# A change to a kernel

A Trainium2 kernel in Tile for eight cores. Each change is traced through the code before it is run; then its result is given, and at the end why.

## The inputs

From the reference program:

~~~python
D_MODEL = 1024
BATCH = 1
SEQ = 1024
DEPTH = 1
PLE_DIM = 256
D_RNN = 1280
RNN_BLOCKS = 10
RNN_BLOCK_W = D_RNN // RNN_BLOCKS
CONV_W = 4
LRU_C = 8.0
HEAD_DIM = 128
HEADS_PER_GROUP = 4
ATTN_PATTERNS = ((128, 1), (512, 4), (2048, 16))
N_GROUPS = len(ATTN_PATTERNS)
ATT_W = HEADS_PER_GROUP * HEAD_DIM
QKV_W = N_GROUPS * 3 * ATT_W
N_BRANCH = 2
N_IN = 2 * D_RNN + QKV_W + ATT_W + N_BRANCH * D_MODEL
ROPE_THETA = 10000.0
EPS = 1e-6
OFF_Z_RNN = D_RNN
OFF_QKV = 2 * D_RNN
OFF_Z_ATT = OFF_QKV + QKV_W
OFF_GATES = OFF_Z_ATT + ATT_W
kernel_name = "hybrid_rglru_dilated_attn_block"
_drawn_inputs = setup_float32
def setup_float32(seed: int = 0) -> dict:
    key = jax.random.key(0)
    ks = jax.random.split(key, 24)
    f32 = jnp.float32
    def nrm(k, shape, scale):
        return jax.random.normal(k, shape, f32) * scale
    u = jax.random.uniform(ks[9], (DEPTH, D_RNN), f32, minval=0.9, maxval=0.999)
    return {
        "x": nrm(ks[0], (BATCH, SEQ, D_MODEL), 1.0),
        "p": nrm(ks[1], (DEPTH, BATCH, SEQ, PLE_DIM), 1.0),
        "norm_mix": 1.0 + nrm(ks[2], (DEPTH, D_MODEL), 0.02),
        "w_in": nrm(ks[3], (DEPTH, D_MODEL, N_IN), D_MODEL ** -0.5),
        "b_in": nrm(ks[4], (DEPTH, N_IN), 0.01),
        "conv_w": nrm(ks[5], (DEPTH, CONV_W, D_RNN), CONV_W ** -0.5),
        "conv_b": nrm(ks[6], (DEPTH, D_RNN), 0.01),
        "w_rg_a": nrm(ks[7], (DEPTH, RNN_BLOCKS, RNN_BLOCK_W, RNN_BLOCK_W), RNN_BLOCK_W ** -0.5),
        "b_rg_a": nrm(ks[8], (DEPTH, D_RNN), 0.01),
        "w_rg_x": nrm(ks[10], (DEPTH, RNN_BLOCKS, RNN_BLOCK_W, RNN_BLOCK_W), RNN_BLOCK_W ** -0.5),
        "b_rg_x": nrm(ks[11], (DEPTH, D_RNN), 0.01),
        "lru_lambda": jnp.log(u) - jnp.log1p(-u),
        "q_norm": 1.0 + nrm(ks[12], (DEPTH, N_GROUPS, HEAD_DIM), 0.02),
        "k_norm": 1.0 + nrm(ks[13], (DEPTH, N_GROUPS, HEAD_DIM), 0.02),
        "w_o_rnn": nrm(ks[14], (DEPTH, D_RNN, D_MODEL), D_RNN ** -0.5),
        "w_o_att": nrm(ks[15], (DEPTH, ATT_W, D_MODEL), ATT_W ** -0.5),
        "w_out": nrm(ks[16], (DEPTH, D_MODEL, D_MODEL), D_MODEL ** -0.5),
        "norm_ple": 1.0 + nrm(ks[17], (DEPTH, D_MODEL), 0.02),
        "w_ple_gate": nrm(ks[18], (DEPTH, D_MODEL, D_MODEL), D_MODEL ** -0.5),
        "b_ple_gate": nrm(ks[19], (DEPTH, D_MODEL), 0.01),
        "w_ple": nrm(ks[20], (DEPTH, PLE_DIM, D_MODEL), PLE_DIM ** -0.5),
    }
def setup_float32(seed=0):
    import zlib
    import numpy as np
    out = dict(_drawn_inputs(seed))
    spreads = {}
    factors = {'norm_mix': 8.0,
     'b_in': 8.0,
     'conv_b': 24.238,
     'b_rg_a': 64.0,
     'b_rg_x': 64.0,
     'q_norm': 8.0,
     'k_norm': 8.0,
     'norm_ple': 64.0,
     'b_ple_gate': 64.0,
     'p': 3.089,
     'w_ple_gate': 4.625,
     'w_ple': 3.092}
    for name, (base, spread) in spreads.items():
        noise = np.random.default_rng([zlib.crc32(name.encode()), seed]).standard_normal(out[name].shape)
        drawn = base * np.exp(spread * noise) if base else spread * noise
        out[name] = __import__('jax').numpy.asarray(drawn.astype(out[name].dtype))
    for name, factor in factors.items():
        out[name] = (out[name] * factor).astype(out[name].dtype)
    return out
def setup_inputs():
    return {k: jnp.asarray(v).astype(jnp.bfloat16) for k, v in setup_float32(0).items()}
~~~

## The kernel

This version passes the check below. Parts that the changes do not touch are left out, as marked.

~~~python
import numpy as np
import ml_dtypes
from concourse import mybir, bass
from concourse.libnrt import CoreAddress, get_dma_mask_from_physical
from concourse.replica_groups import logical_to_physical_core_id
BF = mybir.dt.bfloat16
FH = mybir.dt.float16
F32 = mybir.dt.float32
ALU = mybir.AluOpType
ACTF = mybir.ActivationFunctionType
AX = mybir.AxisListType
GROUP = [list(range(8))]
OFF_QKV = 2560
OFF_ZA = OFF_QKV + 4608
OFF_G = OFF_ZA + 512
NEG = -1e30
SCALE = 128.0 ** -0.5
EPS = 1e-6
def input_shard_spec():
    return {"p": (None, None, ("core_a", "core_b", "hbm"), None)}
def _tables():
    bf = ml_dtypes.bfloat16
# ... lines 23 to 53 left out
    for c in range(8):
        h = c // 2
        A = [c, 8, 9, 10 + c, 18, 19]
# ... lines 57 to 83 left out
def chip_of(arm):
    me = arm.logical % 8
    return me, [logical_to_physical_core_id(arm.logical - me + r, arm.node_id_4) for r in range(8)]
def kernel(tc, ins, outs):
    with tc.manual_schedule(engines={mybir.EngineType.Activation, mybir.EngineType.PE, mybir.EngineType.DVE}):
        _body(tc, ins, outs)
def _body(tc, ins, outs):
# ... lines 91 to 105 left out
    def table(i):
        act.add_instruction(mybir.InstLoadActFuncSet(name=nc.get_next_instruction_name(), act_func_set_id=i, ins=[], outs=[]))
    EXP_TANH, LN_EXP = 0, 6
    with tc.tile_pool(name="main", bufs=1) as P, \
            tc.tile_pool(name="psum", bufs=6, space=bass.MemoryType.PSUM) as PS, \
            tc.tile_pool(name="psum2", bufs=2, space=bass.MemoryType.PSUM) as PS2:
        def wt(name, shape=(128, 1024), dt=BF):
            return P.tile(list(shape), dt, name=name, tag="w2k", bufs=28)
        def bank(dt=F32):
            return PS.tile([128, 512 if dt == F32 else 1024], dt, name="bank", tag="bank")
        idt = P.tile([128, 2, 128], FH, name="idt")
        act.dma_start(out=idt[:], in_=idt_d[:, 0:2, :])
        ident, perm = idt[:, 0], idt[:, 1]
        nm8 = P.tile([8, 128], BF, name="nm8")
        act.dma_start(out=nm8[:], in_=ins["norm_mix"][0].rearrange("(r c) -> r c", c=128))
        onesb = P.tile([128, 128], BF, name="onesb")
        pool.memset(onesb[:], 1.0)
        pA = P.tile([128, 128], BF, name="pA")
        pB = P.tile([128, 128], BF, name="pB")
        pool.memset(pA[:], 0.0)
        pool.memset(pB[:], 0.0)
        epsb = P.tile([128, 2], F32, name="epsb")
# ... lines 128 to 130 left out
        sel = P.tile([128, 2, 64], BF, name="sel")
        table(LN_EXP)
        xs = []
        xr_d = x.rearrange("(u two) d -> two u d", two=2)
        def wcols(name, col):
            t = wt(name)
            nc.sync.dma_start(out=t[:].rearrange("p (k n) -> p k n", k=8), in_=w_in[:, :, bass.ds(col, 128)])
            return t[:].rearrange("p (k n) -> p k n", k=8)
        def wqkv(g, j):
            return wcols(f"w_{g}_{j}", OFF_QKV + g * 1536 + j * 512 + hh * 128)
        W = {}
        def load_x(t):
            xt = wt(f"x{t}")
            src = xr_d[bass.ds(s if t < 4 else so, 1), 128 * (t % 4):128 * (t % 4) + 128, :]
            nc.sync.dma_start(out=xt[:], in_=src.rearrange("o u d -> u (o d)"))
            xs.append(xt)
# ... lines 147 to 160 left out
        pool.dma_start(out=pB[40:43, :], in_=ins["q_norm"][0])
        pool.dma_start(out=pB[43:46, :], in_=ins["k_norm"][0])
        cc = P.tile([128, 20], F32, name="cc")
        act.dma_start(out=cc[:], in_=cc_d[bass.ds(pid, 1)].rearrange("o p a -> p (o a)"))
        cs = P.tile([128, 2, 1024], FH, name="cs")
        nc.sync.dma_start(out=cs[:], in_=cs_d[bass.ds(s, 1)].rearrange("o p a b -> p (o a) b"))
        W[0, 2] = wqkv(0, 2)
        rg = P.tile([128, 3, 2, 128], BF, name="rg")
# ... lines 169 to 172 left out
        w_xe = P.tile([128, 8, 256], BF, name="w_xe")
        nc.sync.dma_start(out=w_xe[:], in_=w_in[:, :, 1024:1280])
        bv = P.tile([1, 3, 128], BF, name="bv")
# ... lines 176 to 182 left out
        mk = P.tile([128, 2048], BF, name="mk")
        nc.sync.dma_start(out=mk[:], in_=mk_d[bass.ds(s, 1)].rearrange("o p a -> p (o a)"))
        w_zm = wcols("w_zm", 1280 + pid * 128)
        w_ze = P.tile([128, 8, 256], BF, name="w_ze")
        nc.sync.dma_start(out=w_ze[:], in_=w_in[:, :, 2304:2560])
        w_g = [wcols(f"w_g{j}", OFF_G + 1024 * j + pid * 128) for j in range(2)]
        def t1k(name, dt=FH):
            return P.tile([128, 512], dt, name=name, tag="t_" + name, bufs=2)
        def r4(name):
            return P.tile([128, 1024], F32, name=name, tag="r4", bufs=5)
        def r2(name):
            return P.tile([128, 1028], FH, name=name, tag="r2", bufs=7)
        nmx = P.tile([128, 8], F32, name="nmx")
        pc = P.tile([128, 64], F32, name="pc")
        ph = P.tile([128, 64], F32, name="ph")
        hnT = P.tile([128, 8, 1026], FH, name="hnT", tag="hnT")
        dve.memset(hnT[:, :, 0:2], 0.0)
        ssq = P.tile([128, 8], F32, name="ssq")
        rst = P.tile([128, 8], F32, name="rst")
        xns = {}
        def square(t, eng):
            junk = P.tile([128, 2560], FH, name="junk", tag="S", bufs=2)
            if eng is act:
                act.activation(junk[:, 0:1024], xs[t][:], ACTF.Square, accum_out=ssq[:, t:t + 1])
            else:
                dve.scalar_tensor_tensor(out=junk[:, 0:1024], in0=xs[t][:], scalar=1.0, in1=xs[t][:],
                                         op0=ALU.mult, op1=ALU.mult, accum_out=ssq[:, t:t + 1])
        def rstd_pair(t0):
            act.activation(rst[:, t0:t0 + 2], ssq[:, t0:t0 + 2], ACTF.Ln, scale=1.0 / 1024, bias=epsb[:, 0:1])
            act.activation(rst[:, t0:t0 + 2], rst[:, t0:t0 + 2], ACTF.Exp, scale=-0.5)
        def normed(t):
            xn = P.tile([128, 1024], FH, name="xn", tag="w2k", bufs=28)
            dve.tensor_scalar(out=xn[:], in0=xs[t][:], scalar1=rst[:, t:t + 1], scalar2=None, op0=ALU.mult)
            xns[t] = xn
        def evac_hn(k, half, src):
            dst = hnT[:, k, 2 + 512 * half:2 + 512 * half + 512]
            if k % 2 == 0:
                dve.tensor_scalar(out=dst, in0=src, scalar1=nmx[:, k:k + 1], scalar2=None, op0=ALU.mult)
            else:
                act.activation(dst, src, ACTF.Copy, scale=nmx[:, k:k + 1])
        def transposes(half):
            for k in range(8):
                ps = bank(FH)
                for t in range(4):
                    pe.transpose(ps[:, 128 * t:128 * t + 128], xns[4 * half + t][:, 128 * k:128 * k + 128], ident)
                evac_hn(k, half, ps[:, 0:512])
        own = [hnT[:, k, 2:514] for k in range(8)]
        oth = [hnT[:, k, 514:1026] for k in range(8)]
        def proj(w, rhs, n=512):
            ps = bank()
            for k in range(8):
                pe.matmul(ps[:, 0:n], lhsT=w[:, k, :], rhs=rhs[k], start=(k == 0), stop=(k == 7))
            return ps
        warm = PS2.tile([128, 512], F32, name="po", tag="po")
        for i in range(72):
            pe.matmul(warm[:, 0:128], lhsT=onesb[:], rhs=onesb[:], start=True, stop=True)
        ident8 = P.tile([8, 8], BF, name="ident8")
        dve.tensor_copy(out=ident8[:], in_=ident[0:8, 0:8])
        ps = bank(BF)
        pe.transpose(ps[:, 0:8], nm8[:], ident8[:])
        dve.tensor_copy(out=nmx[:], in_=ps[:, 0:8])
        tbk = [bank(FH) for j in range(4)]
        def tile_transposes(t):
            normed(t)
            for k in range(8):
                o = 512 * (k % 2) + 128 * t
                pe.transpose(tbk[k // 2][:, o:o + 128], xns[t][:, 128 * k:128 * k + 128], ident)
        for t0 in (0, 2):
            square(t0, act)
            square(t0 + 1, act)
            rstd_pair(t0)
            tile_transposes(t0)
            tile_transposes(t0 + 1)
        for k in range(8):
            evac_hn(k, 0, tbk[k // 2][:, 512 * (k % 2):512 * (k % 2) + 512])
        ps = bank()
        pe.matmul(ps[:, 0:64], lhsT=pA[:], rhs=sel[:, 0, :], start=True, stop=False)
        pe.matmul(ps[:, 0:64], lhsT=pB[:], rhs=sel[:, 1, :], start=False, stop=True)
        dve.tensor_copy(out=pc[:], in_=ps[:, 0:64])
        dve.tensor_scalar(out=ph[:], in0=pc[:], scalar1=0.5, scalar2=None, op0=ALU.mult)
        xr = r2("xr")
        dve.memset(xr[:, 0:3], 0.0)
        def x_main(off, rhs):
            ps = proj(w_xm, rhs)
            act.activation(xr[:, bass.ds(off + 3, 512, 2)], ps[:], ACTF.Identity, bias=pc[:, 0:1])
        Ko = P.tile([128, 512], FH, name="K0o")
        Kt = {0: P.tile([128, 512], FH, name="K0"), 1: P.tile([128, 512], FH, name="K1"), 2: P.tile([128, 512], FH, name="K2")}
        Qt = [P.tile([128, 512], FH, name=f"Q{g}") for g in range(3)]
        rqs = P.tile([128, 12], F32, name="rqs")
        pg = P.tile([128, 6, 128], FH, name="pg")
        def make_pg(g):
            for j in range(2):
                dve.tensor_scalar(out=pg[:, 3 * j + g], in0=perm, scalar1=pc[:, 42 + 3 * j + g:43 + 3 * j + g], scalar2=None, op0=ALU.mult)
        make_pg(0)
        class QK:
            def __init__(self, g, j, half):
                self.g, self.j, self.half = g, j, half
                c = 3 * g + j
                ps = proj(W[g, j], own if half == 0 else oth)
                self.raw = raw = t1k("raw")
                self.sq = sq = t1k("sq", BF)
                self.ta = ta = t1k("ta")
                act.activation(raw[:], ps[:], ACTF.Identity, bias=pc[:, 6 + c:7 + c])
                cos = cs[:, 0, 512 * half:512 * half + 512]
                pool.tensor_tensor(out=sq[:], in0=raw[:], in1=raw[:], op=ALU.mult)
                pool.tensor_tensor(out=ta[:], in0=raw[:], in1=cos, op=ALU.mult)
            def rot(self):
                g, j, half, raw, sq = self.g, self.j, self.half, self.raw, self.sq
                pr = self.pr = bank()
                pe.matmul(pr[:], lhsT=pg[:, 3 * j + g], rhs=raw[:], start=True, stop=True)
                pq = self.pq = bank()
                if j == 1:
                    pe.matmul(pq[:], lhsT=onesb[:], rhs=sq[:], start=True, stop=True)
                else:
                    for b in range(2):
                        for rho in range(2):
                            i = 2 * b + rho
                            pe.matmul(pq[:, i:i + 1], lhsT=sq[:, 256 * b + rho:256 * b + 256:2], rhs=onesb[:, 0:1], start=True, stop=True)
            def turn(self):
                g, j, half, ta = self.g, self.j, self.half, self.ta
                tb = t1k("tb")
                sin = cs[:, 1, 512 * half:512 * half + 512]
                dve.tensor_tensor(out=tb[:], in0=self.pr[:], in1=sin, op=ALU.mult)
                gain = pc[:, 42 + 3 * j + g:43 + 3 * j + g]
                dve.scalar_tensor_tensor(out=(ta if j == 1 else Qt[g])[:], in0=ta[:], scalar=gain, in1=tb[:], op0=ALU.mult, op1=ALU.add)
            def norm(self):
                g, half, pq = self.g, self.half, self.pq
                if self.j == 1:
                    lk = t1k("lk", F32)
                    self.rk = rk = t1k("rk")
                    act.activation(lk[:], pq[:], ACTF.Ln, scale=1.0 / 128, bias=epsb[:, 0:1])
                    act.activation(rk[:], lk[:], ACTF.Exp, scale=-0.5)
                else:
                    act.activation(rqs[:, 4 * g:4 * g + 4], pq[:, 0:4], ACTF.Ln, scale=1.0 / 128, bias=epsb[:, 0:1])
                    act.activation(rqs[:, 4 * g:4 * g + 4], rqs[:, 4 * g:4 * g + 4], ACTF.Exp, scale=-0.5)
            def key(self):
                dve.tensor_tensor(out=Kt[self.g][:, 512 * self.half:512 * self.half + 512], in0=self.ta[:], in1=self.rk[:], op=ALU.mult)
        V0 = [P.tile([128, 4, 128], FH, name=f"V0{o}") for o in range(2)]
        vb = P.tile([128, 3, 128], BF, name="vb")
        def v_bias():
            ps = bank()
            pe.matmul(ps[:, 0:384], lhsT=onesb[0:1, :], rhs=bv[0:1].rearrange("o g n -> o (g n)"), start=True, stop=True)
            dve.tensor_copy(out=vb[:].rearrange("p g n -> p (g n)"), in_=ps[:, 0:384])
        def v0(half):
            ps = bank()
            for t in range(4):
                o = 2 + 512 * half + 128 * t
                for k in range(8):
                    pe.matmul(ps[:, 128 * t:128 * t + 128], lhsT=hnT[:, k, o:o + 128], rhs=W[0, 2][:, k, :], start=(k == 0), stop=(k == 7))
            def evac():
              dve.tensor_tensor(out=V0[0][:], in0=ps[:].rearrange("p (t n) -> p t n", t=4),
                              in1=vb[:, 0:1].to_broadcast([128, 4, 128]), op=ALU.add)
            return evac
        V12 = P.tile([128, 2, 2, 2, 128], FH, name="V12")
        def v12(g):
            ps = bank()
            for nb in range(2):
                for rho in range(2):
                    o = 2 + 256 * nb + rho
                    i = 2 * nb + rho
                    for k in range(8):
                        pe.matmul(ps[:, 128 * i:128 * i + 128], lhsT=hnT[:, k, o:o + 255:2], rhs=W[g, 2][:, k, :], start=(k == 0), stop=(k == 7))
            def evac():
              dve.tensor_tensor(out=V12[:, g - 1].rearrange("p a b n -> p (a b) n"), in0=ps[:].rearrange("p (t n) -> p t n", t=4),
                              in1=vb[:, g:g + 1].to_broadcast([128, 4, 128]), op=ALU.add)
            return evac
        def zhalf(ps, n, col, zb):
            act.activation(zb, ps[:, 0:n], ACTF.Identity, scale=0.5, bias=ph[:, col:col + 1])
        x_main(s, own)
        square(4, dve)
        square(5, dve)
        rstd_pair(4)
        normed(4)
        normed(5)
        k0 = QK(0, 1, 0)
        square(6, dve)
        square(7, act)
        rstd_pair(6)
        normed(6)
        normed(7)
        q0 = QK(0, 0, 0)
        k0.rot()
        k0.turn()
        transposes(1)
        q0.rot()
        q0.turn()
# ... lines 369 to 374 left out
        hno = P.tile([128, 8, 132], FH, name="hno")
        pool.tensor_copy(out=hno[:, :, bass.ds(s, 66, 2)], in_=hnT[:, :, bass.ds(pid * 64, 66)])
        pool.tensor_copy(out=hno[:, :, bass.ds(so, 66, 2)], in_=hnT[:, :, bass.ds(pid * 64 + 512, 66)])
        v_bias()
        xc = r2("xc")
# ... lines 380 to 386 left out
        dve.scalar_tensor_tensor(out=xc[:, 0:1024], in0=xr[:, 3:1027], scalar=pc[:, 21:22], in1=ca[:], op0=ALU.mult, op1=ALU.add)
        k1 = QK(1, 1, 0)
        xre = P.tile([128, 2, 132], FH, name="xre")
        for e in range(2):
            ps = proj(w_xe[:, :, 128 * e:128 * e + 128], [hno[:, k, :] for k in range(8)], 132)
            act.activation(xre[:, e, :], ps[:, 0:132], ACTF.Identity, bias=pc[:, 1 + e:2 + e])
        dve.tensor_scalar(out=xre[:, :, 0:4], in0=xre[:, :, 0:4], scalar1=cc[:, 0:1], scalar2=None, op0=ALU.mult)
        xce = P.tile([128, 2, 128], FH, name="xce")
        ce = P.tile([128, 10, 128], F32, name="ce", tag="S", bufs=2)[:, 0:4].rearrange("p (a e) t -> p a e t", a=2)
# ... lines 396 to 408 left out
        sp = P.tile([128, 4, 3], F32, name="sp")
        act.activation(sp[:, 0], lam, ACTF.Abs)
        act.activation(sp[:, 1], sp[:, 0], ACTF.Exp, scale=-1.0)
        act.activation(sp[:, 2], sp[:, 1], ACTF.Ln, bias=1.0)
        dve.tensor_scalar(out=sp[:, 3], in0=lam, scalar1=-1.0, scalar2=0.0, op0=ALU.mult, op1=ALU.max)
        lsc = P.tile([128, 3, 3], F32, name="lsc")
        dve.tensor_tensor(out=lsc[:, 1], in0=sp[:, 2], in1=sp[:, 3], op=ALU.add)
        dve.tensor_scalar(out=lsc[:, 0], in0=lsc[:, 1], scalar1=-4.0, scalar2=None, op0=ALU.mult)
        dve.tensor_scalar(out=lsc[:, 1], in0=lsc[:, 1], scalar1=4.0, scalar2=None, op0=ALU.mult)
        v12e = v12(1)
        q1.rot()
# ... lines 420 to 433 left out
        Tre = P.tile([128, 2, 128], F32, name="Tre")
        Tie = P.tile([128, 2, 128], FH, name="Tie")
        trs = P.tile([128, 2], F32, name="trs")
        rps = {}
        for n in range(2):
            for j in range(2):
                rps[n, j] = bank()
                pe.matmul(rps[n, j][:], lhsT=rg[:, 0, j, :], rhs=xc[:, 512 * n:512 * n + 512], start=True, stop=True)
            act.activation(Tr[:, 512 * n:512 * n + 512], rps[n, 0][:], ACTF.Tanh, scale=0.5, bias=ph[:, 33:34])
            act.activation(Ti[:, 512 * n:512 * n + 512], rps[n, 1][:], ACTF.Tanh, scale=0.5, bias=ph[:, 36:37])
        for j in range(2):
            ps = bank()
            for e in range(2):
                pe.matmul(ps[:, 128 * e:128 * e + 128], lhsT=rg[:, 1 + e, j, :], rhs=xce[:, e, :], start=True, stop=True)
            for e in range(2):
                src = ps[:, 128 * e:128 * e + 128]
                bb = ph[:, 34 + 3 * j + e:35 + 3 * j + e]
                act.activation(Tre[:, e] if j == 0 else Tie[:, e], src, ACTF.Tanh, scale=0.5, bias=bb)
        v = r2("v")
        ve = P.tile([128, 2, 128], FH, name="ve")
        dve.scalar_tensor_tensor(out=v[:, 0:1024], in0=Ti[:, 0:1024], scalar=1.0, in1=xc[:, 0:1024], op0=ALU.add, op1=ALU.mult)
        for e in range(2):
            dve.tensor_scalar(out=Tre[:, e], in0=Tre[:, e], scalar1=1.0, scalar2=lsc[:, 1, 1 + e:2 + e], op0=ALU.add, op1=ALU.mult)
        dve.tensor_reduce(out=trs[:], in_=Tre[:], axis=AX.X, op=ALU.add)
        k2 = QK(2, 1, 0)
        th = r4("th")
        a = r4("a")
        a2 = r4("a2")
        act.activation(a[:], Tr[:], ACTF.Exp, scale=lsc[:, 0, 0:1], bias=lsc[:, 0, 0:1])
        act.activation(th[:], Tr[:], ACTF.Tanh, scale=lsc[:, 1, 0:1], bias=lsc[:, 1, 0:1])
        dve.scalar_tensor_tensor(out=ve[:], in0=Tie[:], scalar=1.0, in1=xce[:], op0=ALU.add, op1=ALU.mult)
        v12e = v12(2)
        v12e()
        the = P.tile([128, 2, 128], F32, name="the")
        ae = P.tile([128, 2, 128], F32, name="ae")
        a2e = P.tile([128, 2, 128], F32, name="a2e")
        car = P.tile([128, 4], F32, name="car")
        act.activation(ae[:], Tre[:], ACTF.Exp, scale=-1.0)
        act.activation(the[:], Tre[:], ACTF.Tanh)
        act.activation(car[:, 0:2], trs[:], ACTF.Exp, scale=-1.0)
        dve.tensor_tensor(out=a2e[:], in0=ae[:], in1=ae[:], op=ALU.mult)
        dve.scalar_tensor_tensor(out=a2e[:], in0=a2e[:], scalar=1.0, in1=the[:], op0=ALU.add, op1=ALU.mult)
        q2 = QK(2, 0, 0)
        pool.tensor_tensor(out=a2[:], in0=a[:], in1=a[:], op=ALU.mult)
        k2.rot()
        k2.turn()
        table(LN_EXP)
        zab, zaT = t1k("raw"), t1k("ta")
        ps_za = proj(w_za, own)
        q2.rot()
        q2.turn()
        k2.norm()
        k2.key()
        q2.norm()
        zhalf(ps_za, 512, 15, zab[:])
        mu = r2("mu")
        mue = P.tile([128, 2, 128], FH, name="mue")
        act.activation(a2e[:], a2e[:], ACTF.Ln, scale=0.25, bias=epsb[:, 1:2])
        act.activation(mue[:], a2e[:], ACTF.Exp, scale=0.5)
        dve.tensor_scalar(out=mue[:, :, 0:1], in0=mue[:, :, 0:1], scalar1=cc[:, 0:1], scalar2=cc[:, 1:2], op0=ALU.mult, op1=ALU.add)
        dve.tensor_tensor(out=ve[:], in0=ve[:], in1=mue[:], op=ALU.mult)
        he = P.tile([128, 2, 128], F32, name="he")
        for e in range(2):
            dve.tensor_tensor_scan(out=he[:, e], data0=ae[:, e], data1=ve[:, e], initial=0.0, op0=ALU.mult, op1=ALU.add)
        dve.tensor_copy(out=car[:, 2:4], in_=he[:, :, 127])
        dve.scalar_tensor_tensor(out=a2[:], in0=a2[:], scalar=1.0, in1=th[:], op0=ALU.add, op1=ALU.mult)
        cg = P.tile([128, 8, 4], F32, name="cg")
        with tc.collective(replica_groups=GROUP, shared_outs=[cg[:]], sems=1) as c1:
            inc = c1.remote_dma_broadcast_einops(cg[:], car[:], remote_sem=c1.sems[0], repeat="R p c -> S p R c")
            c1.wait_inc(c1.sems[0], inc, acquire=[cg[:]])
        hm = r2("hm")
        zat = P.tile([128, 512], FH, name="zat")
        sa = P.tile([128, 8, 64], FH, name="sa")
        ra = P.tile([128, 8, 64], FH, name="ra")
        sav = sa[:].rearrange("p c i -> p (c i)")
        class Tile4:
            def __init__(self, b, rho):
# ... lines 511 to 516 left out
                self.S = S = P.tile([128, 1280], F32, name="S", tag="S", bufs=2)
                self.m4 = m4 = P.tile([128, 8], F32, name="m4", tag="m4", bufs=4)
                qi = 2 * b + rho
                col = 0
                idx = 0
                def mm(ps, po, n, kap, g):
                    pe.matmul(ps[:, po:po + n], lhsT=Qt[g][:, qc], rhs=kap, start=True, stop=True)
                def mask(ps, n, g, m):
                    nonlocal col, idx
                    dve.tensor_tensor_reduce(out=S[:, col:col + n], in0=ps, in1=m, scale=rqs[:, 4 * g + qi:4 * g + qi + 1],
                                             scalar=-3e38, op0=ALU.add, op1=ALU.max, accum_out=m4[:, idx:idx + 1])
                    col += n
                    idx += 1
                ka = [t[:, base:base + n0] for t in (Kt[0], Ko)]
                if b == 0:
                    ps = bank()
                    for o in range(2):
                        mm(ps, n0 * o, n0, ka[o], 0)
                    mask(ps[:, 0:512], 512, 0, mk[:, 768 * rho + 128:768 * rho + 640])
                else:
                    pss = [bank(), bank()]
                    mm(pss[0], 0, 384, ka[0], 0)
                    mm(pss[1], 0, 256, ka[1][:, 128:384], 0)
                    mm(pss[1], 256, 128, ka[1][:, 0:128], 0)
                    for o in range(2):
# ... lines 542 to 551 left out
            def exp(self):
                S, m4, col = self.S, self.m4, self.col
                self.Pt = Pt = P.tile([128, 1280], FH, name="Pt", tag="Pt", bufs=3)
                act.activation(Pt[:, 0:col], S[:, 0:col], ACTF.Exp, scale=SCALE, bias=m4[:, 5:6], accum_out=m4[:, 6:7])
                dve.reciprocal(out=m4[:, 7:8], in_=m4[:, 6:7])
                self.dg = dg = P.tile([128, 128], FH, name="dg", tag="dg", bufs=2)
                dve.tensor_scalar(out=dg[:], in0=ident, scalar1=m4[:, 7:8], scalar2=None, op0=ALU.mult)
            def pt(self):
                nch = self.col // 128
                b, rho, n0, base = self.b, self.rho, self.n0, self.base
                self.PT = PT = P.tile([128, 10, 128], FH, name="PT", tag="PT", bufs=2)
                for c0 in range(0, nch, 4):
                    c1_ = min(nch, c0 + 4)
                    ps = bank()
                    for c in range(c0, c1_):
                        pe.matmul(ps[:, 128 * (c - c0):128 * (c - c0) + 128], lhsT=self.Pt[:, 128 * c:128 * c + 128], rhs=self.dg[:], start=True, stop=True)
                    dst = PT[:, c0:c1_].rearrange("p c q -> p (c q)")
                    if c0 == 4:
                        dve.tensor_copy(out=dst, in_=ps[:, 0:128 * (c1_ - c0)])
                    else:
                        act.copy(out=dst, in_=ps[:, 0:128 * (c1_ - c0)])
            def pv(self):
                nch = self.col // 128
                b, rho, n0, base = self.b, self.rho, self.n0, self.base
                vs = []
                for o in range(2):
                    for c in ((1, 2, 0) if (b, o) == (1, 1) else range(n0 // 128)):
                        vs.append(V0[o][:, base // 128 + c, :])
                for g in (1, 2):
                    for nb in range(b + 1):
                        vs.append(V12[:, g - 1, nb, rho, :])
                assert len(vs) == nch
                po = PS2.tile([128, 512], F32, name="po", tag="po")
                for c in range(nch):
                    pe.matmul(po[:, 0:128], lhsT=vs[c], rhs=self.PT[:, c, :], start=(c == 0), stop=(c == nch - 1))
                dve.tensor_tensor(out=sav[:, self.qc], in0=po[:, 0:128], in1=zat[:, self.qc], op=ALU.mult)
        zb, zT = r2("zb"), r2("zT")
        def z_main(off, rhs):
            ps = proj(w_zm, rhs)
            zhalf(ps, 512, 3, zb[:, bass.ds(off, 512, 2)])
        ze = P.tile([128, 2, 2, 128], FH, name="ze")
        snd = P.tile([128, 8, 3, 2, 64], FH, name="snd")
        rcv = P.tile([128, 8, 3, 2, 64], FH, name="rcv")
        def gate(j, off, rhs):
            ps = proj(w_g[j], rhs)
            dst = snd[:, :, 1 + j].rearrange("p c a i -> p c (a i)")[:, :, bass.ds(off * 64, 64)]
            act.activation(dst, ps[:].rearrange("p (c i) -> p c i", c=8), ACTF.Tanh, scale=0.5, bias=ph[:, 16 + j:17 + j])
        z_main(s, own)
        T0 = Tile4(0, 0)
        act.activation(a2[:], a2[:], ACTF.Ln, scale=0.25, bias=epsb[:, 1:2])
        act.activation(mu[:, 0:1024], a2[:], ACTF.Exp, scale=0.5)
        z_main(so, oth)
        T1 = Tile4(0, 1)
        dve.memset(mu[:, 0:1], 0.5)
        dve.tensor_tensor(out=v[:, 0:1024], in0=v[:, 0:1024], in1=mu[:, 0:1024], op=ALU.mult)
        dve.tensor_tensor_scan(out=hm[:, 0:1024], data0=a[:], data1=v[:, 0:1024], initial=0.0, op0=ALU.mult, op1=ALU.add)
        table(EXP_TANH)
        T0.exp()
        T1.exp()
        act.activation(zaT[:], zab[:], ACTF.Tanh)
        dve.scalar_tensor_tensor(out=zat[:], in0=zaT[:], scalar=1.0, in1=zab[:], op0=ALU.add, op1=ALU.mult)
        act.activation(zT[:, 0:1024], zb[:, 0:1024], ACTF.Tanh)
        for e in range(2):
            ps = proj(w_ze[:, :, 128 * e:128 * e + 128], [hno[:, k, 4:132] for k in range(8)], 128)
            zhalf(ps, 128, 4 + e, ze[:, 0, e])
        act.activation(ze[:, 1], ze[:, 0], ACTF.Tanh)
        gate(0, s, own)
        T0.pt()
        T2 = Tile4(1, 0)
        gate(0, so, oth)
        T0.pv()
        T1.pt()
        T2.exp()
        dve.scalar_tensor_tensor(out=zb[:, 0:1024], in0=zT[:, 0:1024], scalar=1.0, in1=zb[:, 0:1024], op0=ALU.add, op1=ALU.mult)
        T3 = Tile4(1, 1)
        gate(1, s, own)
        T1.pv()
        T3.exp()
        dve.scalar_tensor_tensor(out=ze[:, 0], in0=ze[:, 1], scalar=1.0, in1=ze[:, 0], op0=ALU.add, op1=ALU.mult)
        cp = P.tile([128, 3, 2, 8], F32, name="cp")
        for e in range(2):
            dve.tensor_tensor(out=cp[:, 0, e], in0=cg[:, :, e], in1=cc[:, 2:10], op=ALU.mult)
            dve.tensor_tensor(out=cp[:, 1, e], in0=cg[:, :, 2 + e], in1=cc[:, 2:10], op=ALU.mult)
        for e in range(2):
            dve.tensor_tensor(out=cp[:, 0, e], in0=cp[:, 0, e], in1=cc[:, 10:18], op=ALU.add)
        for e in range(2):
            dve.tensor_tensor_scan(out=cp[:, 2, e], data0=cp[:, 0, e], data1=cp[:, 1, e], initial=0.0, op0=ALU.mult, op1=ALU.add)
        for e in range(2):
            dve.tensor_tensor_scan(out=he[:, e], data0=ae[:, e], data1=ve[:, e], initial=cp[:, 2, e, 7:8], op0=ALU.mult, op1=ALU.add)
        gate(1, so, oth)
        for par in range(2):
            pool.tensor_tensor(
                out=snd[:, :, 0, par, :],
                in0=hm[:, par:1024:2].rearrange("p (c i) -> p c i", c=8),
                in1=zb[:, par:1024:2].rearrange("p (c i) -> p c i", c=8), op=ALU.mult)
        yx = P.tile([128, 2, 2, 64], FH, name="yx")
        for par in range(2):
            dve.tensor_tensor(out=yx[:, :, par, :], in0=he[:, :, par::2], in1=ze[:, 0, :, par::2], op=ALU.mult)
        with tc.collective(replica_groups=GROUP, shared_outs=[rcv[:]], sems=1) as c2:
# ... lines 651 to 653 left out
            c2.wait_inc(c2.sems[0], inc, acquire=[rcv[:]])
        T2.pt()
        T3.pt()
        pin = P.tile([128, 256], BF, name="pin")
        psrc = ins["p"][0, 0].rearrange("(i two) k -> two i k", two=2)
        for par in range(2):
            nc.sync.dma_start(out=pin[64 * par:64 * par + 64, :], in_=psrc[par])
        identb = P.tile([128, 2, 128], BF, name="identb")
        dve.tensor_copy(out=identb[:, 0], in_=ident)
        dve.tensor_scalar(out=identb[:, 1], in0=ident, scalar1=2.0, scalar2=None, op0=ALU.mult)
        ps = bank(BF)
        for k in range(2):
            pe.transpose(ps[:, 128 * k:128 * k + 128], pin[:, 128 * k:128 * k + 128], identb[:, 0])
        pT = P.tile([128, 2, 128], BF, name="pT")
        dve.tensor_copy(out=pT[:].rearrange("p a b -> p (a b)"), in_=ps[:, 0:256])
        T2.pv()
        T3.pv()
        with tc.collective(replica_groups=GROUP, shared_outs=[ra[:]], sems=1) as c3:
            inc = c3.remote_dma_broadcast_einops(ra[:], sa[:], remote_sem=c3.sems[0], rearrange="R p S f -> S p R f")
            c3.wait_inc(c3.sems[0], inc, acquire=[ra[:]])
        table(LN_EXP)
        def wrows(name, key, n):
            src = ins[key][0].rearrange("(k p) n -> p k n", p=128)
            r = []
            for k in range(n):
                t = wt(f"{name}{k}")
                nc.sync.dma_start(out=t[:], in_=src[:, k, :])
                r.append(t)
            return r
        w_or = wrows("w_or", "w_o_rnn", 10)
        w_pl = wrows("w_pl", "w_ple", 2)
# ... lines 685 to 691 left out
        bpg = P.tile([1, 1024], BF, name="bpg")
        nc.sync.dma_start(out=bpg[:], in_=ins["b_ple_gate"][0:1, :])
        peh = r2("peh")
        def p_half(n):
            ps = bank()
            for k in range(2):
                pe.matmul(ps[:], lhsT=pT[:, k, :], rhs=w_pl[k][:, 512 * n:512 * n + 512], start=(k == 0), stop=(k == 1))
            act.mul(peh[:, 512 * n:512 * n + 512], ps[:], 0.5)
        p_half(0)
        yk = [rcv[:, r, 0].rearrange("p a i -> p (a i)") for r in range(8)]
        yk += [yx[:, e].rearrange("p a i -> p (a i)") for e in range(2)]
        mg = P.tile([128, 8, 128], BF, name="mg", tag="w2k", bufs=28)
        yrs = r4("yrs")
        for q in range(2):
            ps = bank()
            for d in range(4):
                dd = 4 * q + d
# ... lines 709 to 714 left out
        ops = [PS2.tile([128, 512], F32, name="po", tag="po") for n in range(2)]
        for q in range(2):
            ps = bank()
            for d in range(4):
                dd = 4 * q + d
                for k in range(4):
                    pe.matmul(ps[:, 128 * d:128 * d + 128], lhsT=w_oa[k][:, 128 * dd:128 * dd + 128],
                              rhs=ra[:, 2 * k:2 * k + 2].rearrange("p a i -> p (a i)"), start=(k == 0), stop=(k == 3))
            tmp = t1k("lk", F32)
            dve.scalar_tensor_tensor(
                out=tmp[:].rearrange("p (d t) -> p d t", d=4),
# ... lines 726 to 728 left out
        for n in range(2):
            pe.matmul(ops[n][:], lhsT=identb[:, 1], rhs=xres[:, 512 * n:512 * n + 512], start=True, stop=False)
        x1p = r2("x1p")
        fs = P.tile([128, 8], F32, name="fs")
        junk2 = P.tile([128, 2560], FH, name="junk2", tag="S", bufs=2)
        xh = P.tile([128, 1024], FH, name="xh", tag="w2k", bufs=28)
        rnT = P.tile([128, 8, 128], FH, name="rnT", tag="w2k", bufs=28)
        for kh in range(2):
            for n in range(2):
                for k in range(4 * kh, 4 * kh + 4):
                    pe.matmul(ops[n][:], lhsT=mg[:, k, :], rhs=w_ou[k][:, 512 * n:512 * n + 512], start=False, stop=(k == 7))
        gps = [bank() for n in range(2)]
        def to_chan(n):
            act.activation(xh[:, 512 * n:512 * n + 512], ops[n][:], ACTF.Copy, scale=0.5)
            ps = bank(FH)
            for d in range(4):
                k = 4 * n + d
                pe.transpose(ps[:, 128 * d:128 * d + 128], xh[:, 128 * k:128 * k + 128], ident)
            for d in range(4):
                k = 4 * n + d
                dve.tensor_scalar(out=rnT[:, k, :], in0=ps[:, 128 * d:128 * d + 128], scalar1=pc[:, 56 + k:57 + k], scalar2=1.0 / 64, op0=ALU.mult, op1=ALU.mult)
        def gate_half(kh, n):
            for k in range(4 * kh, 4 * kh + 4):
                pe.matmul(gps[n][:], lhsT=rnT[:, k, :], rhs=w_pg[k][:, 512 * n:512 * n + 512], start=(k == 0), stop=False)
        to_chan(0)
        p_half(1)
        gate_half(0, 0)
        to_chan(1)
        gate_half(0, 1)
        for n in range(2):
            act.activation(junk2[:, 512 * n:512 * n + 512], ops[n][:], ACTF.Square, scale=0.5, accum_out=fs[:, n:n + 1])
        dve.tensor_tensor(out=fs[:, 2:3], in0=fs[:, 0:1], in1=fs[:, 1:2], op=ALU.add)
        act.activation(fs[:, 3:4], fs[:, 2:3], ACTF.Ln, scale=1.0 / 1024, bias=epsb[:, 0:1])
        act.activation(fs[:, 4:5], fs[:, 3:4], ACTF.Exp, scale=0.5)
        act.activation(fs[:, 5:6], fs[:, 3:4], ACTF.Exp, scale=-0.5)
        table(EXP_TANH)
        rms = P.tile([128, 1], FH, name="rms")
        dve.tensor_scalar(out=rms[:], in0=fs[:, 4:5], scalar1=1.0 / 64, scalar2=None, op0=ALU.mult)
        dve.tensor_scalar(out=fs[:, 6:7], in0=fs[:, 5:6], scalar1=32.0, scalar2=None, op0=ALU.mult)
        for k in (4, 5):
            pe.matmul(gps[0][:], lhsT=rnT[:, k, :], rhs=w_pg[k][:, 0:512], start=False, stop=False)
        ps = bank()
        pe.matmul(ps[0:1, 0:128], lhsT=rms[:], rhs=ident, start=True, stop=True)
        rrow = P.tile([1, 128], FH, name="rrow")
        dve.tensor_copy(out=rrow[:], in_=ps[0:1, 0:128])
        for k in (6, 7):
            pe.matmul(gps[0][:], lhsT=rnT[:, k, :], rhs=w_pg[k][:, 0:512], start=False, stop=False)
        for n in range(2):
            dve.scalar_tensor_tensor(out=x1p[:, 512 * n:512 * n + 512], in0=ops[n][:], scalar=0.5, in1=peh[:, 512 * n:512 * n + 512], op0=ALU.mult, op1=ALU.add)
        fin = P.tile([128, 2, 512], BF, name="fin", tag="w2k", bufs=28)
        every = P.tile([128, 2, 8, 512], BF, name="every", tag="hnT")
        od = outs[0][0].rearrange("(c i two) d -> two i c d", two=2, i=64)
        for n in range(2):
            if n == 1:
                gate_half(1, 1)
            pe.matmul(gps[n][:], lhsT=rrow[:], rhs=bpg[:, 512 * n:512 * n + 512], start=False, stop=True)
            T = t1k("raw")
            tp = t1k("ta")
            for q in (0, 256):
                o = 512 * n + q
                act.activation(T[:, q:q + 256], gps[n][:, q:q + 256], ACTF.Tanh, scale=fs[:, 6:7])
                dve.tensor_tensor(out=tp[:, q:q + 256], in0=T[:, q:q + 256], in1=peh[:, o:o + 256], op=ALU.mult)
                dve.tensor_tensor(out=fin[:, n, q:q + 256], in0=tp[:, q:q + 256], in1=x1p[:, o:o + 256], op=ALU.add)
        with tc.collective(replica_groups=GROUP, shared_outs=[every[:]], sems=4) as c4:
# ... lines 793 to 812 left out
~~~

## The check

Each version is built for the chip and then run in the instruction-level simulator with its race detector on. The run must end, and the outputs must be finite and agree with the reference within bounds. A version can fail by a data race, a semaphore race, a deadlock, NaN or inf, wrong values, a read of memory that it has not written, or a refusal by the build. The simulator fills memory that was never written with NaN and refuses most reads of bytes that still belong to an earlier tile. Tile gives a tile its slot at its first write; tiles of one tag take their slots in the order in which the code first writes them, while other ready work may be reordered; a deadlock over slots is found when the kernel is built.

## Change 1, to the kernel above

~~~diff
--- before.py
+++ after.py
@@ -199,7 +199,6 @@
         dve.memset(hnT[:, :, 0:2], 0.0)
         ssq = P.tile([128, 8], F32, name="ssq")
         rst = P.tile([128, 8], F32, name="rst")
-        xns = {}
         def square(t, eng):
             junk = P.tile([128, 2560], FH, name="junk", tag="S", bufs=2)
             if eng is act:
@@ -210,22 +209,19 @@
         def rstd_pair(t0):
             act.activation(rst[:, t0:t0 + 2], ssq[:, t0:t0 + 2], ACTF.Ln, scale=1.0 / 1024, bias=epsb[:, 0:1])
             act.activation(rst[:, t0:t0 + 2], rst[:, t0:t0 + 2], ACTF.Exp, scale=-0.5)
-        def normed(t):
-            xn = P.tile([128, 1024], FH, name="xn", tag="w2k", bufs=28)
-            dve.tensor_scalar(out=xn[:], in0=xs[t][:], scalar1=rst[:, t:t + 1], scalar2=None, op0=ALU.mult)
-            xns[t] = xn
         def evac_hn(k, half, src):
             dst = hnT[:, k, 2 + 512 * half:2 + 512 * half + 512]
             if k % 2 == 0:
                 dve.tensor_scalar(out=dst, in0=src, scalar1=nmx[:, k:k + 1], scalar2=None, op0=ALU.mult)
             else:
                 act.activation(dst, src, ACTF.Copy, scale=nmx[:, k:k + 1])
+        late = {}
         def transposes(half):
             for k in range(8):
-                ps = bank(FH)
+                ps = bank()
                 for t in range(4):
-                    pe.transpose(ps[:, 128 * t:128 * t + 128], xns[4 * half + t][:, 128 * k:128 * k + 128], ident)
-                evac_hn(k, half, ps[:, 0:512])
+                    late[4 * half + t](k, ps)
+                evac_hn(k, half, ps[:])
         own = [hnT[:, k, 2:514] for k in range(8)]
         oth = [hnT[:, k, 514:1026] for k in range(8)]
         def proj(w, rhs, n=512):
@@ -241,20 +237,29 @@
         ps = bank(BF)
         pe.transpose(ps[:, 0:8], nm8[:], ident8[:])
         dve.tensor_copy(out=nmx[:], in_=ps[:, 0:8])
-        tbk = [bank(FH) for j in range(4)]
-        def tile_transposes(t):
-            normed(t)
+        tbk = [bank() for j in range(6)] + [PS2.tile([128, 512], F32, name="po", tag="po") for j in range(2)]
+        def diag(t):
+            dgx = P.tile([128, 128], FH, name="dgx", tag="dgx", bufs=4)
+            dve.tensor_scalar(out=dgx[:], in0=ident, scalar1=rst[:, t:t + 1], scalar2=None, op0=ALU.mult)
+            def mm(k, ps):
+                o = 128 * (t % 4)
+                pe.matmul(ps[:, o:o + 128], lhsT=xs[t][:, 128 * k:128 * k + 128], rhs=dgx[:], start=True, stop=True)
+            late[t] = mm
+        square(0, act)
+        square(1, dve)
+        square(2, act)
+        rstd_pair(0)
+        diag(0)
+        diag(1)
+        square(3, dve)
+        rstd_pair(2)
+        diag(2)
+        diag(3)
+        for t in range(4):
             for k in range(8):
-                o = 512 * (k % 2) + 128 * t
-                pe.transpose(tbk[k // 2][:, o:o + 128], xns[t][:, 128 * k:128 * k + 128], ident)
-        for t0 in (0, 2):
-            square(t0, act)
-            square(t0 + 1, act)
-            rstd_pair(t0)
-            tile_transposes(t0)
-            tile_transposes(t0 + 1)
+                late[t](k, tbk[k])
         for k in range(8):
-            evac_hn(k, 0, tbk[k // 2][:, 512 * (k % 2):512 * (k % 2) + 512])
+            evac_hn(k, 0, tbk[k][:])
         ps = bank()
         pe.matmul(ps[:, 0:64], lhsT=pA[:], rhs=sel[:, 0, :], start=True, stop=False)
         pe.matmul(ps[:, 0:64], lhsT=pB[:], rhs=sel[:, 1, :], start=False, stop=True)
@@ -348,18 +353,18 @@
             return evac
         def zhalf(ps, n, col, zb):
             act.activation(zb, ps[:, 0:n], ACTF.Identity, scale=0.5, bias=ph[:, col:col + 1])
+        square(4, dve)
+        square(5, act)
         x_main(s, own)
-        square(4, dve)
-        square(5, dve)
         rstd_pair(4)
-        normed(4)
-        normed(5)
+        diag(4)
+        diag(5)
         k0 = QK(0, 1, 0)
         square(6, dve)
         square(7, act)
         rstd_pair(6)
-        normed(6)
-        normed(7)
+        diag(6)
+        diag(7)
         q0 = QK(0, 0, 0)
         k0.rot()
         k0.turn()
@@ -441,6 +446,7 @@
                 pe.matmul(rps[n, j][:], lhsT=rg[:, 0, j, :], rhs=xc[:, 512 * n:512 * n + 512], start=True, stop=True)
             act.activation(Tr[:, 512 * n:512 * n + 512], rps[n, 0][:], ACTF.Tanh, scale=0.5, bias=ph[:, 33:34])
             act.activation(Ti[:, 512 * n:512 * n + 512], rps[n, 1][:], ACTF.Tanh, scale=0.5, bias=ph[:, 36:37])
+        k2 = QK(2, 1, 0)
         for j in range(2):
             ps = bank()
             for e in range(2):
@@ -455,7 +461,6 @@
         for e in range(2):
             dve.tensor_scalar(out=Tre[:, e], in0=Tre[:, e], scalar1=1.0, scalar2=lsc[:, 1, 1 + e:2 + e], op0=ALU.add, op1=ALU.mult)
         dve.tensor_reduce(out=trs[:], in_=Tre[:], axis=AX.X, op=ALU.add)
-        k2 = QK(2, 1, 0)
         th = r4("th")
         a = r4("a")
         a2 = r4("a2")
@@ -477,6 +482,7 @@
         pool.tensor_tensor(out=a2[:], in0=a[:], in1=a[:], op=ALU.mult)
         k2.rot()
         k2.turn()
+        dve.scalar_tensor_tensor(out=a2[:], in0=a2[:], scalar=1.0, in1=th[:], op0=ALU.add, op1=ALU.mult)
         table(LN_EXP)
         zab, zaT = t1k("raw"), t1k("ta")
         ps_za = proj(w_za, own)
@@ -496,7 +502,6 @@
         for e in range(2):
             dve.tensor_tensor_scan(out=he[:, e], data0=ae[:, e], data1=ve[:, e], initial=0.0, op0=ALU.mult, op1=ALU.add)
         dve.tensor_copy(out=car[:, 2:4], in_=he[:, :, 127])
-        dve.scalar_tensor_tensor(out=a2[:], in0=a2[:], scalar=1.0, in1=th[:], op0=ALU.add, op1=ALU.mult)
         cg = P.tile([128, 8, 4], F32, name="cg")
         with tc.collective(replica_groups=GROUP, shared_outs=[cg[:]], sems=1) as c1:
             inc = c1.remote_dma_broadcast_einops(cg[:], car[:], remote_sem=c1.sems[0], repeat="R p c -> S p R c")
@@ -602,31 +607,32 @@
         act.activation(mu[:, 0:1024], a2[:], ACTF.Exp, scale=0.5)
         z_main(so, oth)
         T1 = Tile4(0, 1)
-        dve.memset(mu[:, 0:1], 0.5)
-        dve.tensor_tensor(out=v[:, 0:1024], in0=v[:, 0:1024], in1=mu[:, 0:1024], op=ALU.mult)
-        dve.tensor_tensor_scan(out=hm[:, 0:1024], data0=a[:], data1=v[:, 0:1024], initial=0.0, op0=ALU.mult, op1=ALU.add)
         table(EXP_TANH)
         T0.exp()
         T1.exp()
         act.activation(zaT[:], zab[:], ACTF.Tanh)
-        dve.scalar_tensor_tensor(out=zat[:], in0=zaT[:], scalar=1.0, in1=zab[:], op0=ALU.add, op1=ALU.mult)
-        act.activation(zT[:, 0:1024], zb[:, 0:1024], ACTF.Tanh)
         for e in range(2):
             ps = proj(w_ze[:, :, 128 * e:128 * e + 128], [hno[:, k, 4:132] for k in range(8)], 128)
             zhalf(ps, 128, 4 + e, ze[:, 0, e])
+        gate(0, s, own)
+        T2 = Tile4(1, 0)
+        dve.scalar_tensor_tensor(out=zat[:], in0=zaT[:], scalar=1.0, in1=zab[:], op0=ALU.add, op1=ALU.mult)
+        T0.pt()
+        act.activation(zT[:, 0:1024], zb[:, 0:1024], ACTF.Tanh)
         act.activation(ze[:, 1], ze[:, 0], ACTF.Tanh)
-        gate(0, s, own)
-        T0.pt()
-        T2 = Tile4(1, 0)
+        pool.tensor_tensor(out=zT[:, 0:1024], in0=zT[:, 0:1024], in1=zb[:, 0:1024], op=ALU.mult)
+        pool.tensor_tensor(out=zb[:, 0:1024], in0=zT[:, 0:1024], in1=zb[:, 0:1024], op=ALU.add)
+        dve.memset(mu[:, 0:1], 0.5)
+        dve.tensor_tensor(out=v[:, 0:1024], in0=v[:, 0:1024], in1=mu[:, 0:1024], op=ALU.mult)
         gate(0, so, oth)
+        T2.exp()
+        T3 = Tile4(1, 1)
         T0.pv()
         T1.pt()
-        T2.exp()
-        dve.scalar_tensor_tensor(out=zb[:, 0:1024], in0=zT[:, 0:1024], scalar=1.0, in1=zb[:, 0:1024], op0=ALU.add, op1=ALU.mult)
-        T3 = Tile4(1, 1)
+        dve.tensor_tensor_scan(out=hm[:, 0:1024], data0=a[:], data1=v[:, 0:1024], initial=0.0, op0=ALU.mult, op1=ALU.add)
         gate(1, s, own)
+        T3.exp()
         T1.pv()
-        T3.exp()
         dve.scalar_tensor_tensor(out=ze[:, 0], in0=ze[:, 1], scalar=1.0, in1=ze[:, 0], op0=ALU.add, op1=ALU.mult)
         cp = P.tile([128, 3, 2, 8], F32, name="cp")
         for e in range(2):
@@ -696,8 +702,8 @@
             ps = bank()
             for k in range(2):
                 pe.matmul(ps[:], lhsT=pT[:, k, :], rhs=w_pl[k][:, 512 * n:512 * n + 512], start=(k == 0), stop=(k == 1))
-            act.mul(peh[:, 512 * n:512 * n + 512], ps[:], 0.5)
-        p_half(0)
+            return lambda: act.mul(peh[:, 512 * n:512 * n + 512], ps[:], 0.5)
+        p_half(0)()
         yk = [rcv[:, r, 0].rearrange("p a i -> p (a i)") for r in range(8)]
         yk += [yx[:, e].rearrange("p a i -> p (a i)") for e in range(2)]
         mg = P.tile([128, 8, 128], BF, name="mg", tag="w2k", bufs=28)
@@ -744,6 +750,7 @@
             for d in range(4):
                 k = 4 * n + d
                 pe.transpose(ps[:, 128 * d:128 * d + 128], xh[:, 128 * k:128 * k + 128], ident)
+            act.activation(junk2[:, 512 * n:512 * n + 512], ops[n][:], ACTF.Square, scale=0.5, accum_out=fs[:, n:n + 1])
             for d in range(4):
                 k = 4 * n + d
                 dve.tensor_scalar(out=rnT[:, k, :], in0=ps[:, 128 * d:128 * d + 128], scalar1=pc[:, 56 + k:57 + k], scalar2=1.0 / 64, op0=ALU.mult, op1=ALU.mult)
@@ -751,16 +758,15 @@
             for k in range(4 * kh, 4 * kh + 4):
                 pe.matmul(gps[n][:], lhsT=rnT[:, k, :], rhs=w_pg[k][:, 512 * n:512 * n + 512], start=(k == 0), stop=False)
         to_chan(0)
-        p_half(1)
+        peh1 = p_half(1)
         gate_half(0, 0)
         to_chan(1)
         gate_half(0, 1)
-        for n in range(2):
-            act.activation(junk2[:, 512 * n:512 * n + 512], ops[n][:], ACTF.Square, scale=0.5, accum_out=fs[:, n:n + 1])
         dve.tensor_tensor(out=fs[:, 2:3], in0=fs[:, 0:1], in1=fs[:, 1:2], op=ALU.add)
         act.activation(fs[:, 3:4], fs[:, 2:3], ACTF.Ln, scale=1.0 / 1024, bias=epsb[:, 0:1])
         act.activation(fs[:, 4:5], fs[:, 3:4], ACTF.Exp, scale=0.5)
         act.activation(fs[:, 5:6], fs[:, 3:4], ACTF.Exp, scale=-0.5)
+        peh1()
         table(EXP_TANH)
         rms = P.tile([128, 1], FH, name="rms")
         dve.tensor_scalar(out=rms[:], in0=fs[:, 4:5], scalar1=1.0 / 64, scalar2=None, op0=ALU.mult)
~~~

### Trace

**Step 1. The hunks.**
- a) `xns` and `normed` go. `transposes` takes F32 banks and calls `late[...]`.
- b) `tbk` becomes six `bank` tiles plus two `po` tiles. `diag` adds tag `dgx`, four [128,128] FH slots. Squares 1 and 3 move to `dve`.
- c) `square(5)` moves to `act`, before `x_main`. `diag(4..7)` replaces `normed`.
- d) `k2 = QK(2, 1, 0)` moves above the edge-gate loop.
- e) The `a2` product moves above `table(LN_EXP)`.
- f) The attention section is reordered: `T2`, `T3`, `zat`, `mu`, the `hm` scan. The `zb` product becomes two `pool` operations.
- g) `p_half` returns its evacuation, and `peh1()` runs later. The Squares move into `to_chan`.

**Step 2. Is the diagonal matmul the right value?** `lhsT=xs[t][:, 128k:128k+128]`, `rhs=dgx[:]` gives out[channel, token] = x[token, channel] * rst[token]. This is the old transpose of the normalized tile. The operands are BF with FH, as in `proj` (BF weights, FH `hnT`). The output is fp32, 128 columns at o = 128*(t%4); four fill 2 KiB. Each matmul is its own start/stop group, so cleared written-bits in that bank cost nothing: the Trainium skill's PSUM page says the bits are cleared and the data is kept. `mm` closes over its own `t`.

**Step 3. Banks in the first phase.** The `nmx` bank takes slot 0 and `tbk[0..4]` take slots 1 to 5. `tbk[5]` takes slot 0 once `dve.tensor_copy(out=nmx[:]...)` is done, which precedes `diag` on DVE. `warm` holds one `po` slot, `tbk[6]` the other, and `tbk[7]` follows the 72 warm matmuls on the same PE queue. The next `bank()` needs only `evac_hn(0)`. No cycle.

**Step 4. `dgx` slots and squares.** `diag(0..3)` fill four slots. `diag(4)` needs the eight t=0 matmuls, which are earlier on PE; `diag(7)` needs t=3's. All four late diagonals exist before `transposes(1)`. ACT runs square 0, square 2, `rstd_pair(0)`; DVE runs square 1, `diag(0)`. The pair waits for DVE square 1, which waits for nothing later. `junk` has two slots: square 2 follows square 0 on ACT, square 3 follows square 1 on DVE. Square 4 needs junk 2, square 5 needs junk 3. All ordered.

**Step 5. `w2k`.** Eight `xn` tiles leave, so demand falls. `xs[4..7]` now live until `transposes(1)`, with weights behind them, but the loads that reuse their slots wait only on readers that come earlier in the code.

**Step 6. `k2` and `a2`.** `k2`'s `raw`, `sq` and `ta` need `k1`'s to be released. No `k1` line stands between the new and old places, so the release point is unaltered. `k2`'s bank adds one to the gate banks, which ACT reads at once. For `a2`, the `pool` square and `th` both precede the moved DVE line; its reader, the Ln, is later.

**Step 7. Attention order.** `T2` reuses `T0`'s `S` after `T0.exp()`. `dg` has two slots: `T2.exp()` needs `T0.pt()`, which stands before it; `T3.exp()` needs `T1.pt()`, also before it. `Pt` slot three is `T2`'s, and `T3` needs `T0.pt()`. `PT` for `T2` needs `T0.pv()`. `zat` precedes `T0.pv()`. Banks turn over inside each call.

**Step 8. `zb`, `mu`, `hm`.** `pool` computes zT*zb, then + zb, which equals (zT+1)*zb; both operands are SBUF FH, so GpSimd may read them. The extra fp16 rounding is small. `mu[:, 0:1]` is set after the Exp and before the product. The scan follows and precedes the `snd` products. `hm` now follows `zT` in tag `r2`; the oldest tile there, `xr`, was last needed by the convolution, so no slot wait closes a loop.

**Step 9. Tail.** `p_half(1)` keeps a bank until `peh1()`; beside it are two `gps` banks and `to_chan` banks read by DVE, below six. `peh1()` precedes the `x1p` read. The Squares follow complete `ops` groups, still under LN_EXP; `fs` and `junk2` already exist.

**Step 10. Does the new tag fit SBUF?** The Trainium skill's SBUF page gives about 208 KiB per partition usable, 212,992 bytes. The sum, per partition:
- `w2k` 57,344; `r4` 20,480; `r2` 7 x 2,080 padded = 14,560. Running 92,384.
- t1k tags 10,240 plus `lk` 4,096; `S` 10,240; `Pt` 7,680; `PT` 5,120; `dg` 512. Running 130,272.
- `hnT` 16,416; `cs`, `mk`, `w_xe`, `w_ze` 16,384; K and Q 7,168. Running 170,240.
- `pg` 1,536; `V0` 2,048; `V12` 2,048; `vb` 768; `hno` 2,112; `rg` 1,536. Running 180,288.
- `snd`, `rcv` 12,288; `sa`, `ra`, `zat` 3,072; five F32 edge tiles 5,120; `Tie`, `mue`, `ve`, `xce` 2,048; `xre` 544; `yx` 512; `ze` 1,024. Running 204,896.
- `bpg` 2,048; `bv` 768; `idt` 512; `onesb`, `pA`, `pB` 768; `sel`, `nm8` 512; `pin`, `pT`, `identb` 1,536; `pc`, `ph` 512. Running 211,552.
- Small tiles (`cc`, `cp`, `cg`, `rrow`, `m4` and the rest) about 1,280. Total about 212,832.

That is about 160 bytes under the limit before the change, without tiles on the omitted lines. `dgx` adds 4 x 256 = 1,024 bytes under a new tag; the removed `xn` shared `w2k`, whose 28 slots stay. The result is about 213,856, some 860 bytes over.

**Step 11. How firm is that?** The usable figure is approximate, and unseen tiles can only enlarge the base total. A passing version within a couple of hundred bytes of 208 KiB fits a kernel whose `bufs` were raised until full; an actual limit somewhat higher would absorb 1 KiB. No printed line frees the space.

**Step 12. Weighing.** Dataflow, slot order and values hold on every printed line. The one open fault is space: the new `dgx` tag takes the printed total past the usable partition, which the build would meet before anything runs. The forecast is a refusal for lack of SBUF, with real doubt about the exact limit.

Verdict before the run: the build refuses it (chance of passing: 46 in 100).

### Result

The version was refused by the build.

~~~text
ValueError: Not enough space for pool "main" with 208.84375 kb per partition, max_allocated=0 in MemoryType.SB. There was 207.8740234375 kb per partition left
Pool allocated at kernel.py:124
~~~

## Why change 1 failed

Another version passed the same check. Against the failing version:

~~~diff
--- before.py
+++ after.py
@@ -239,11 +239,13 @@
         dve.tensor_copy(out=nmx[:], in_=ps[:, 0:8])
         tbk = [bank() for j in range(6)] + [PS2.tile([128, 512], F32, name="po", tag="po") for j in range(2)]
         def diag(t):
-            dgx = P.tile([128, 128], FH, name="dgx", tag="dgx", bufs=4)
-            dve.tensor_scalar(out=dgx[:], in0=ident, scalar1=rst[:, t:t + 1], scalar2=None, op0=ALU.mult)
+            if t % 4 == 0:
+                late["dg"] = t1k("tb")
+            dgx = late["dg"][:, 128 * (t % 4):128 * (t % 4) + 128]
+            dve.tensor_scalar(out=dgx, in0=ident, scalar1=rst[:, t:t + 1], scalar2=None, op0=ALU.mult)
             def mm(k, ps):
                 o = 128 * (t % 4)
-                pe.matmul(ps[:, o:o + 128], lhsT=xs[t][:, 128 * k:128 * k + 128], rhs=dgx[:], start=True, stop=True)
+                pe.matmul(ps[:, o:o + 128], lhsT=xs[t][:, 128 * k:128 * k + 128], rhs=dgx, start=True, stop=True)
             late[t] = mm
         square(0, act)
         square(1, dve)
~~~

The pool `main` no longer fits in SBUF. The message gives its size as 208.84375 kb per partition, which is 213,856 bytes. It gives the space left as 207.8740234375 kb, which is 212,863 bytes. The pool is 993 bytes too large.

The change adds `dgx = P.tile([128, 128], FH, name="dgx", tag="dgx", bufs=4)`. Each slot is 128 fp16 values, 256 bytes per partition, so the new tag reserves 1,024 bytes. Nothing in the change gives them back. The removed `xn` tiles shared the tag `w2k`, whose 28 slots remain. Without `dgx` the pool is 212,832 bytes, 31 under the limit.

The repair drops the tag. `late["dg"] = t1k("tb")` puts four diagonals side by side in one [128, 512] fp16 tile, in a tag that `turn` already uses with two slots. This is a cure: the second set is first written at `diag(4)`, and the next `tb` tile, in `k0.turn()`, reuses the first set's slot, whose matmuls come earlier on the tensor queue.

The deciding rule, the pool total against the space left, comes from the message. The Trainium skill gives only about 208 KiB.

On a chip. The build refuses this version, so no program exists and nothing reaches a chip.

The trace in hindsight. The forecast was right. Step 10 decided it: its sum before the change, 212,832, and after it, 213,856, agree with the message to the byte. The printed tiles, with small ones rounded up to 32 bytes, therefore account for the whole pool.

False in step 10 is the limit: "212,992 bytes" is really 212,863. So "about 160 bytes under" should be 31, and "some 860 bytes over" should be 993.

The result settles step 11's doubt about a higher limit. Step 8's claim that `hm` takes over `xr`'s slot rested on left-out lines: the printed `r2` tiles up to `hm` are seven, so the claim holds only if a tile made on those lines, such as `Ti`, is an eighth; the run does not decide it.

To carry over. When a change gives a tile a new tag in a nearly full SBUF pool, add up slots times padded bytes for every tag, and count nothing as freed when the removed tiles shared a tag whose `bufs` and largest tile stay.
